# A change to a kernel

A Trainium2 kernel in raw Bass. Each change is traced through the code before it is run; then its result is given, and at the end why.

## The inputs

From the reference program:

~~~python
D_MODEL = 1024
BATCH = 1
SEQ = 512
DEPTH = 2
DEC_BATCH = 1
DEC_SEQ = 32
PAST_LEN = 256
CHUNK = 64
HEAD_DIM = 64
N_HEADS_A = 8
N_HEADS_B = 8
WIDTH_A = N_HEADS_A * HEAD_DIM
WIDTH_B = N_HEADS_B * HEAD_DIM
MIX_WIDTH = WIDTH_A + WIDTH_B
IDX_HEADS = 8
IDX_DIM = 64
TOPK_MAX = 256
Q_BLOCK = 128
N_BUCKETS = 32
T5_MAX_DISTANCE = 128
D_FF = 2816
CONV_WIDTH = 3
EPS = 1e-6
PROJ_SPLITS = (WIDTH_A, WIDTH_A, WIDTH_A, WIDTH_B, WIDTH_B, WIDTH_B, IDX_HEADS * IDX_DIM, IDX_DIM, IDX_HEADS)
PROJ_WIDTH = 3 * WIDTH_A + 3 * WIDTH_B + IDX_HEADS * IDX_DIM + IDX_DIM + IDX_HEADS
kernel_name = "hybrid_stickbreaking_dsa_convffn_step"
_drawn_inputs = setup_inputs
def setup_inputs(seed: int = 0) -> dict:
    key = jax.random.key(seed)
    ks = jax.random.split(key, 20)
    f32 = jnp.float32
    nrm = lambda k, shape, s=1.0: jax.random.normal(k, shape, f32) * s
    return {
        "x_prompt": nrm(ks[0], (BATCH, SEQ, D_MODEL)),
        "x_sample": nrm(ks[1], (DEC_BATCH, DEC_SEQ, D_MODEL)),
        "cache_a_k": nrm(ks[2], (DEPTH, DEC_BATCH, PAST_LEN, N_HEADS_A, HEAD_DIM)),
        "cache_a_v": nrm(ks[3], (DEPTH, DEC_BATCH, PAST_LEN, N_HEADS_A, HEAD_DIM)),
        "cache_b_k": nrm(ks[4], (DEPTH, DEC_BATCH, PAST_LEN, N_HEADS_B, HEAD_DIM)),
        "cache_b_v": nrm(ks[5], (DEPTH, DEC_BATCH, PAST_LEN, N_HEADS_B, HEAD_DIM)),
        "cache_idx_k": nrm(ks[6], (DEPTH, DEC_BATCH, PAST_LEN, IDX_DIM)),
        "state_ffn_conv": nrm(ks[7], (DEPTH, DEC_BATCH, CONV_WIDTH - 1, 2 * D_FF)),
        "rel_bias": nrm(ks[8], (N_BUCKETS, N_HEADS_B), 0.5),
        "norm1": 1.0 + nrm(ks[9], (DEPTH, D_MODEL), 0.01),
        "w_in": nrm(ks[10], (DEPTH, D_MODEL, PROJ_WIDTH), D_MODEL ** -0.5),
        "q_norm": 1.0 + nrm(ks[11], (DEPTH, HEAD_DIM), 0.01),
        "k_norm": 1.0 + nrm(ks[12], (DEPTH, HEAD_DIM), 0.01),
        "w_out": nrm(ks[13], (DEPTH, MIX_WIDTH, D_MODEL), MIX_WIDTH ** -0.5),
        "norm2": 1.0 + nrm(ks[14], (DEPTH, D_MODEL), 0.01),
        "w_up": nrm(ks[15], (DEPTH, D_MODEL, 2 * D_FF), D_MODEL ** -0.5),
        "conv_w": nrm(ks[16], (DEPTH, CONV_WIDTH, 2 * D_FF), CONV_WIDTH ** -0.5),
        "conv_b": nrm(ks[17], (DEPTH, 2 * D_FF), 0.01),
        "w_down": nrm(ks[18], (DEPTH, D_FF, D_MODEL), D_FF ** -0.5),
    }
def setup_inputs(seed=0):
    import zlib
    import numpy as np
    out = dict(_drawn_inputs(seed))
    spreads = {}
    factors = {'q_norm': 8.0, 'k_norm': 6.074, 'norm2': 3.924, 'conv_b': 4.445}
    for name, (base, spread) in spreads.items():
        noise = np.random.default_rng([zlib.crc32(name.encode()), seed]).standard_normal(out[name].shape)
        drawn = base * np.exp(spread * noise) if base else spread * noise
        out[name] = __import__('jax').numpy.asarray(drawn.astype(out[name].dtype))
    for name, factor in factors.items():
        out[name] = (out[name] * factor).astype(out[name].dtype)
    return out
~~~

## The kernel

This version passes the check below. Parts that the changes do not touch are left out, as marked.

~~~python
from contextlib import ExitStack
import math
import numpy as np
import concourse.bass as bass
from concourse import mybir
F32 = mybir.dt.float32
F32R = mybir.dt.float32r
BF16 = mybir.dt.bfloat16
ALU = mybir.AluOpType
ACT = mybir.ActivationFunctionType
P = 128
DM, SEQ, DEPTH, DEC, PAST = 1024, 512, 2, 32, 256
CHUNK, HD, NH, IDX_HEADS = 64, 64, 8, 8
DFF = 2816
EPS = 1e-6
N_BUCKETS, T5_MAX = 32, 128
TOK = SEQ + DEC
HALF = TOK // 2
KT = DM // P
PAIRS = NH // 2
QB = SEQ // P
KS = PAST + DEC
SKB = 3
TOPK_P = min(256, SEQ // 4)
TOPK_S = min(256, (PAST + DEC) // 4)
FT = DFF // P
PARTS = [8, 8, FT - 16]
UFT = 2 * FT
BIG = float(2.0 ** 100)
OUTSIDE = -3.0e38
TAKEN = -3.35e38
TAKEN_MAX = -3.2e38
EARLY = 3
AHEAD = KT - 2
X_CHUNKS = 4
LINE = 640
REL0 = 511
ZCAP = 40.0
COLS = [SEQ - c * P for c in range(QB)]
WOFF = [sum((b + 1) * P for b in range(c)) for c in range(QB + 1)]
def t5_bucket_of(rel):
    half, exact = N_BUCKETS // 2, N_BUCKETS // 4
    base = half if rel > 0 else 0
    n = abs(rel)
    if n < exact:
        return base + n
    large = exact + int(np.float32(np.log(np.float32(n / exact)) / np.float32(math.log(T5_MAX / exact)))
                        * np.float32(half - exact))
    return base + min(large, half - 1)
def constants():
    k, q = np.arange(P)[:, None], np.arange(P)[None, :]
    ident = (k == q)
    f = np.stack([ident, np.ones((P, P)), (k // HD == q // HD)]).astype(np.float32)
    neg = np.stack([-(k >= q).astype(np.float32), -np.ones((P, P))]).astype(np.float32)
    rep = (k % DEC == q % DEC) & (k < DEC)
    b = np.stack([ident, np.where(k >= q, -BIG, 0.0), rep]).astype(np.float32)
    hot = np.zeros((N_BUCKETS, LINE), np.float32)
    for r in range(LINE):
        hot[t5_bucket_of(r - REL0), r] = 1.0
    return f, neg, b, hot
class Events:
    def __init__(self, sem, keys, by=1):
        by_layer = keys if isinstance(keys, dict) else {l: keys for l in range(DEPTH)}
        self.sem = sem
        self.nth = {}
        for l in range(DEPTH):
            for k in by_layer[l]:
                assert (l, k) not in self.nth
                self.nth[(l, k)] = (len(self.nth) + 1) * by
        self.total = len(self.nth) * by
    def at(self, layer, key):
        return self.nth[(layer, key)]
    def last(self, layer, key):
        return self.nth[(layer - 1, key)]
def product(kind, i):
    return [("G", kind, i, 0), ("G", kind, i, 1)]
B_TILES = [(2 * p + e, b) for p in range(PAIRS) for b in range(QB) for e in range(2)] + [("s", 0), ("s", 1)]
# ... lines 78 to 81 left out
    def take():
        half = halves.pop(0)
        if half[3] == 1:
            leave.append(("E", *half[1:3]))
        return [half]
    def left():
        unit = leave.pop(0)
        if unit[1] in ("ak", "bv"):
            turn.append(("T", *unit[1:]))
        return [unit]
    def turned():
        return [turn.pop(0)] if turn else []
# ... lines 94 to 107 left out
def b_phase():
    n = len(B_TILES) // 2
    first, half, after = ({j: [] for j in range(n + 1)} for _ in range(3))
    for q in range(PAIRS - 1):
        p, j = q + 1, QB * q
        k = product("bk", p)
        first[j] += [("BR", j)]
        half[j] += (k[0:1] if q else []) + [("N", "bq", p), ("Y", "bq", p)]
        first[j + 1] += [("M", "bq", p), ("W", "bq", p), ("BR", j + 1)]
        half[j + 1] += [k[1], ("E", "bk", p)]
        after[j + 1] += [("S", "bk", p)]
        first[j + 2] += [("N", "bk", p), ("BR", j + 2), ("Y", "bk", p), ("M", "bk", p), ("W", "bk", p)]
        first[j + 3] += [("T", "bk", p - 1), ("BR", j + 3)]
        if p < PAIRS - 1:
            later = product("bq", p + 1)
            half[j + 2] += [later[0]]
            half[j + 3] += [later[1], ("E", "bq", p + 1)]
            after[j + 3] += [("S", "bq", p + 1)]
    last = QB * (PAIRS - 1)
    value = product("bv", PAIRS - 1)
    half[last - 2] += [value[0]]
    half[last] += [value[1], ("E", "bv", PAIRS - 1)]
    first[last + 1] += [("T", "bk", PAIRS - 1), ("T", "bv", PAIRS - 1)]
    half[last + 2] += [("G", "wo", 0, 0)]
    half[last + 4] += [("G", "wo", 1, 0)]
    for j in range(last, n):
        first[j] += [("BR", j)]
    for j in (0, 4, 4, 8, 8):
        first[j] += [("TOPK", 1)]
    for j in (3, 3, 7, 7):
        after[j] += [("TOPK", 1)]
    for p, j in enumerate((1, 1, 5, 9)):
        after[j] += [("QS", p)]
    for j in range(KT // 2):
        after[(9, 11, 11, 12)[j]] += [("O", j)]
    s = []
    for j in range(n + 1):
        if j < n:
            s += [("BL", j), ("BX", 2 * j), ("BX", 2 * j + 1)]
        s += first[j] + half[j]
        if j >= 2 and B_TILES[2 * j - 4][1] == QB - 1:
            s += [("BV", (j - 2) // QB)]
        if j:
            s += [("BT", 2 * j - 2), ("BT", 2 * j - 1)]
        s += after[j]
    s += [("BV", "s")]
    return s
def layer_steps(l):
    halves = product("ik", 0)
    norm = [("R", 1), ("Y", "R", 1), ("M", "R", 1), ("E", "ik", 0)]
    s = [("LK", "i"), halves[0], halves[1], ("LG",)]
    s += product("iq", 0) + norm if l == 0 else norm + product("iq", 0)
    s += [("E", "iq", 0)] + product("iq", 1) + [("E", "iq", 1), ("kci",), ("LK", "a"), ("T", "ik", 0), ("IDX", 0, 0)]
    for p, unit in enumerate((("iq", 2), ("iq", 3), ("av", 0))):
        halves = product(*unit)
        s += [halves[0], ("IDX", p, 1), halves[1], ("E", *unit), ("IDX", p + 1, 0)]
        if l == 0:
            s += [("tile", h) for h in ((0, 1, 2), (3, 4, 5), (6, 7))[p]]
    halves = product("av", 1)
    s += [("kc", "a"), ("LK", "b"), halves[0], ("IDX", PAIRS - 1, 1), halves[1]]
    s += [("T", "av", 0), ("E", "av", 1), ("TOPK", 1)]
    s += product("av", 2) + [("T", "av", 1), ("E", "av", 2), ("kc", "b"), ("LK", "p"), ("TOPK", 1)]
    s += product("aq", 0) + [("T", "av", 2), ("E", "aq", 0), ("TOPK", 1)] + product("ak", 0) + [("E", "ak", 0), ("TOPK", 1)]
    s += product("av", 3) + [("E", "av", 3), ("par",), ("TOPK", 1)]
    for st in a_phase():
        s.append(st)
        if l == 0 and st[0] == "AX" and st[1] < 2:
            s += [("strip", 2 * st[1]), ("strip", 2 * st[1] + 1)] + [("sbias", 4 * st[1] + i) for i in range(4)]
        if st == ("AP", NH - 1):
            s += [("strip", h) for h in range(NH // 2, NH)]
    s += b_phase()
    s += [("O", j) for j in range(KT // 2, KT)]
    s += [("G", "wo", 0, 1), ("E", "wo", 0), ("X", 2, 0), ("G", "wo", 1, 1), ("E", "wo", 1), ("X", 2, 1)]
    for m in range(2, KT):
        s += product("wo", m) + [("E", "wo", m), ("X", 2, m)]
    f = 0
    for part, n in enumerate(PARTS):
        for j in range(n):
            if f + j == 0:
                s += product("ua", 0) + [("R", 2), ("Y", "R", 2), ("M", "R", 2), ("E", "ua", 0)]
            elif j:
                s += product("ua", f + j) + [("E", "ua", f + j)]
            s += product("ug", f + j) + [("E", "ug", f + j)]
            if j < n - 1:
                s += [("F", f + j)]
        f += n
        last = part == len(PARTS) - 1
        if not last:
            s += product("ua", f) + [("F", f - 1), ("E", "ua", f)]
        else:
            s += [("F", f - 1)]
        down = [product("wd", part * KT + m) for m in range(KT)]
        if last:
            down[0:2] = [[down[0][0], down[1][0], down[0][1]], [down[1][1]]]
        for m in range(KT):
            s += down[m]
            if last and l == DEPTH - 1 and m:
                s += [("YT", m - 1)]
            s += [("E", "wd", part * KT + m)]
            if last and m < AHEAD:
                s += [("X", 1, m)] if l < DEPTH - 1 else []
            if last and m == 2:
                s += [("tail",)]
    return s
def schedule():
    bodies = [layer_steps(l) for l in range(DEPTH)]
    units = [st[1:3] for st in bodies[0] if st[0] == "G" and st[3] == 1]
# ... lines 215 to 222 left out
        for st in body:
# ... lines 224 to 232 left out
    return units, out
def ring_before(i, n, slots, total=None):
    if i >= slots:
        return True, i - slots
    return False, max(j for j in range(n) if j % slots == i % slots)
def trunk(nc, io, out):
    units, steps = schedule()
    NU = len(units)
    unit_no = {u: n for n, u in enumerate(units)}
    RAW, SPLIT = 2, 2
    def of_layers(wanted, name=lambda st: st):
        return {l: [name(st) for at, st in steps if at == l and wanted(st)] for l in range(DEPTH)}
# ... lines 245 to 251 left out
        early = ("G", "iq", 1)
# ... lines 253 to 265 left out
    with ctx:
        def sb(name, shape, dt=F32):
            return ctx.enter_context(nc.sbuf_tensor(name, shape, dt))
        def sem(name):
            return ctx.enter_context(nc.semaphore(name))
# ... lines 271 to 273 left out
        with ExitStack() as early:
            def eb(name, shape, dt=F32):
                return early.enter_context(nc.sbuf_tensor(name, shape, dt))
# ... lines 277 to 279 left out
        with ExitStack() as pro:
            x_nat = pro.enter_context(nc.sbuf_tensor("x_nat", [P, QB, DM], F32))
            xs_nat = pro.enter_context(nc.sbuf_tensor("xs_nat", [DEC, DM], F32))
        act_hi = sb("act_hi", [P, PARTS[0], TOK], F32R)
        act_lo = sb("act_lo", [P, PARTS[0], TOK], F32R)
        strip = sb("strip", [P, NH, SEQ])
        bias_s = sb("bias_s", [P, 2, KS])
        raw = sb("raw", [P, RAW, KT, P])
        w_hi = sb("w_hi", [P, SPLIT, KT, P], F32R)
        w_lo = sb("w_lo", [P, SPLIT, KT, P], F32R)
        q_t = sb("q_t", [P, 2, TOK])
        k_t = sb("k_t", [P, 2, TOK])
        ik_t = sb("ik_t", [P, TOK])
        iks_t = sb("iks_t", [P, KS])
        q_smp = sb("q_smp", [P, PAIRS, 2, DEC])
        ks_t = {"a": sb("ksa_t", [P, PAIRS, KS]), "b": sb("ksb_t", [P, PAIRS, KS])}
        vs_nat = {"a": sb("vsa", [P, SKB, NH * HD]), "b": sb("vsb", [P, SKB, NH * HD])}
        cache = sb("cache", [P, 2, NH * HD])
# ... lines 298 to 306 left out
        with ExitStack() as same:
            work = same.enter_context(nc.sbuf_tensor("work", [P, WOFF[QB]], F32))
# ... lines 309 to 331 left out
        U = TOK + 4
# ... lines 333 to 337 left out
        g_ps = [ctx.enter_context(nc.psum_tensor(f"g_ps{i}", [P, 2, 512], F32)) for i in range(2)]
        a_pair = [ctx.enter_context(nc.psum_tensor(f"a_ps{i}", [P, 2, 512], F32)) for i in range(2)]
        a_ps = [a_pair[i // 2][:, i % 2, :] for i in range(4)]
        slots = g_ps + a_pair
        def gslot(l, key):
            return slots[slot_of[(l, key)]]
        line_dram = nc.dram_tensor("bias_line", (NH, LINE), F32, kind="Internal").ap()
        turns_dram = nc.dram_tensor("bias_turns", (NH, P, LINE), F32, kind="Internal").ap()
        def ev(name, keys, by=1):
            return Events(sem(name), keys, by)
        def loaded_at(n):
            return 16 * (n // RAW + 1)
        loaded = [sem(f"loaded{i}") for i in range(RAW)]
        hi_done = sem("hi_done")
        lo_done = sem("lo_done")
        g_full = ev("g_full", ends)
        g_free = [ev(f"g_free{i}", {l: [key for at, key in slot_uses[i] if at == l] for l in range(DEPTH)}) for i in range(4)]
        par_in = ev("par_in", ["p"], 16 * 5)
        gains_in = ev("gains_in", ["g"], 32)
        cache_in = {k: ev("cache_in_" + k, ["k"], 32 if k == "i" else 16) for k in "abi"}
        vcache_in = {k: ev("vcache_in_" + k, ["v"], 16) for k in "ab"}
        x_keys = of_layers(lambda st: st[0] == "X")
# ... lines 360 to 371 left out
        t_done = ev("t_done", of_layers(lambda st: st[0] == "T"))
        rows_out = ev("rows_out", [("ik",)] + [(n, p) for n in ("ak", "bk") for p in range(PAIRS)], 32)
        v_out = ev("v_out", ["a", "b"], 48)
        ikdup = ev("ikdup", ["i"], 32)
        kc_done = ev("kc_done", ["i", "a", "b"])
        IB = QB + 1
        itiles = [(p, b, e) for p in range(PAIRS) for b in range(1, IB) for e in range(2)]
        def score_of(b):
            if b == QB:
                return score[0:DEC, WOFF[QB] - P:]
            return score[:, WOFF[b] - P:WOFF[b + 1] - P]
# ... lines 383 to 398 left out
        o_out = ev("o_out", [("a", p) for p in range(PAIRS)] + [("a", "s")] + [("b", p) for p in range(PAIRS)] + [("b", "s")])
        btiles = B_TILES
        bl_full = ev("bl_full", btiles)
        b_max = ev("b_max", btiles)
        b_exp = ev("b_exp", btiles)
        b_rcp = ev("b_rcp", list(range(len(btiles) // 2)))
        b_nrm = ev("b_nrm", btiles)
        bt_full = ev("bt_full", btiles)
        bt_out = ev("bt_out", btiles)
        o_hi = ev("o_hi", list(range(KT)))
        o_split = ev("o_split", list(range(KT)))
        c_tap = ev("c_tap", [(n, f) for f in range(FT) for n in ("ua", "ug")])
        c_done = ev("c_done", [(n, f) for f in range(FT) for n in ("ua", "ug")])
        silu = ev("silu", list(range(FT)))
        a_prod = ev("a_prod", list(range(FT)))
        a_hi = ev("a_hi", list(range(FT)))
        a_lo = ev("a_lo", list(range(FT)))
# ... lines 416 to 432 left out
        def gview(l, key, parts=P):
            return gslot(l, key)[0:parts, :, 0:HALF]
        def halves(ap):
            return ap.rearrange("p (a b) -> p a b", a=2)
        def unit_shape(n):
            kind, i = units[n]
            if kind == "ik":
                return KT, HD + IDX_HEADS
            if kind == "wd":
                return PARTS[i // KT], P
            return KT, P
        def unit_source(l, n):
# ... lines 445 to 455 left out
            else:
                W = NH * HD
# ... lines 458 to 463 left out
        def q_slot(kind, p):
            return q_use.index((kind, p)) % 2
        def k_slot(kind, p):
            return k_use.index((kind, p)) % 2
        def swap_of(kind, p):
            return strip[:, NH // 2 + (q_slot(kind, p) if kind == "aq" else 2 + k_slot(kind, p)), :]
        def rows_source(kind, p):
            if kind in ("av", "bv"):
                return (nraw, vb)[p % 2][:]
            return k_t[:, k_slot(kind, p), :]
        def z_view(c):
            bank, off = [(0, 0), (1, 0), (2, 0), (1, COLS[1])][c]
            return a_ps[bank][:, off:off + COLS[c]]
        def w_view(t, c):
            off = [0, 512, 1024, 512 + COLS[1]][c]
            return t[:, off:off + COLS[c]]
        ZB = [(0, 512), (512, 512), (1024, 256)]
        SPLIT_W = [512, COLS[1], 256]
        sp_hi = act_hi[:, PAIRS:KT, :].rearrange("p a b -> p (a b)")
        def relu_of(i):
            return prob[:, i % 4, :]
        def a_wts(h, j):
            o, w = ZB[j]
            if h % 2 == 0:
                return wts[:, o:o + w]
            return prob[:, j, 0:w]
        def bt_bank(i):
            t = btiles[i]
            if t[0] != "s" and t[1] < 2:
                return a_ps[2][:, (i % 2) * 256:(i % 2) * 256 + 256]
            return a_ps[2 + i % 2]
        def pair_weights(w, e, c):
            if w == "b":
                return w_view((wts, work)[e], c)
            bank, off = [(0, 0), (1, 0), (2, 0), (1, COLS[1])][c]
            return a_wts(e, bank)[:, off:off + COLS[c]]
        def prob_f(j):
            return prob[:].rearrange("p a b -> p (a b)")[:, 0:TOK] if j % 2 == 0 else nraw[:]
        def norm_raw(kind):
            return nraw[:] if kind == "bq" else o_t[:, KT - 1, :]
        sq_keys = [st for l, st in steps if st[0] == "S" and l == 0]
        def sq_slot(key):
            return sq[:, sq_keys.index(key) % 2, :]
        def x_high(act, which, j):
            act.activation(prob_f(j), x_t[:, j, :], ACT.Copy, scale=gains[:, which - 1, j:j + 1])
            act.drain()
            act.activation(h_hi[:, j, :], prob_f(j), ACT.Copy).then_inc(xg_done.sem, 1)
        def squares(dve, j):
            part, total = sq[:, 0, :], sq[:, 1, :]
            if j == 0:
                dve.tensor_tensor(total, x_t[:, 0, :], x_t[:, 0, :], ALU.mult)
            else:
                dve.tensor_tensor(part, x_t[:, j, :], x_t[:, j, :], ALU.mult)
                dve.drain()
                dve.tensor_tensor(total, total, part, ALU.add)
            dve.drain()
            if j == KT - 1:
                dve.sem_inc(sqx_done.sem, 1)
        def x_low(pool, j):
            pool.tensor_tensor(h_lo[:, j, :], prob_f(j), h_hi[:, j, :].bitcast(F32), ALU.subtract).then_inc(x_split.sem, 1)
        def norm_width(kind):
            return DM if kind == "R" else HD
        def total_of(l, key):
            return a_pair[0][:, :, 0:HALF] if key[0] == "R" else gview(l, ("N", *key))
        def freed(eng, l, key):
            eng.sem_inc(g_free[slot_of[(l, key)]].sem, 1)
        row_keys = [k for l, k in rows_out.nth if l == 0]
        def prev_rows(eng, l, kind, p):
            i = row_keys.index((kind, p) if kind != "ik" else ("ik",))
            if i:
                eng.wait_ge(rows_out.sem, rows_out.at(l, row_keys[i - 1]))
            else:
                if l:
                    eng.wait_ge(tail_out.sem, tail_out.last(l, "t"))
        def idx_blocks(half):
            return (range(1, 3), range(3, IB))[half]
        def idx_shape(b):
            return (b * P, (b + 1) * P, P) if b < QB else (SEQ, KS, DEC)
        def b_width(t):
            return KS if t[0] == "s" else (t[1] + 1) * P
        o_keys = [k for l, k in o_full.nth if l == 0]
        def o_high(j):
            return act_lo[:, (j + KT // 2) % KT, :]
        def f_place(f):
            part = 0
            while f >= PARTS[part]:
                f -= PARTS[part]
                part += 1
            return part, f
        def v_product(pe, l, w, p):
            if w == "b" or p == 0:
                pe.wait_ge(t_done.sem, t_done.at(l, ("T", w + "v", p if w == "b" else PAIRS - 1)))
            key = o_keys[o_keys.index((w, p)) - 1]
            if o_keys.index((w, p)):
                pe.wait_ge(o_out.sem, o_out.at(l, key))
            for c in range(QB):
                for e in range(2):
                    d = slice(e * HD, (e + 1) * HD)
                    mm = pe.matmul(a_ps[3][d, c * P:SEQ], v_nat[:, c, p * P + e * HD:p * P + (e + 1) * HD], pair_weights(w, e, c),
                                   start=(c == 0), stop=(c == QB - 1), skip_group_check=True)
            mm.then_inc(o_full.sem, 1)
        def sample_values(pe, w, at):
            for p in range(PAIRS):
                for kb in range(SKB):
                    r = P if kb < 2 else DEC
                    for e in range(2):
                        o = at(p, kb) + e * DEC
                        mm = pe.matmul(a_ps[3][e * HD:(e + 1) * HD, p * DEC:(p + 1) * DEC], vs_nat[w][0:r, kb, p * P + e * HD:p * P + (e + 1) * HD],
                                       wts[0:r, o:o + DEC], start=(kb == 0), stop=(kb == SKB - 1), skip_group_check=True)
            return mm
        def user_done(eng, l, kind, p):
            def w(e, key):
                eng.wait_ge(e.sem, e.at(l, key))
# ... lines 577 to 588 left out
        def q_free(eng, l, kind, p):
            same, m = ring_before(q_use.index((kind, p)), len(q_use), 2)
            if same or l:
                user_done(eng, l if same else l - 1, *q_use[m])
        def k_free(eng, l, kind, p):
            same, m = ring_before(k_use.index((kind, p)), len(k_use), 2)
            if same or l:
                user_done(eng, l if same else l - 1, *k_use[m])
        def topk_rounds(dve, l):
            prompt = [(P, score_of(b), excl[:, WOFF[b]:WOFF[b + 1]]) for b in range(1, QB)]
            sample = [(DEC, score_of(QB), excl_s[:])]
            if l:
                dve.wait_ge(bl_full.sem, bl_full.last(l, ("s", 1)))
            for b in range(1, QB):
                dve.memset(score_of(b)[0:CHUNK, b * P + CHUNK:(b + 1) * P], OUTSIDE)
# ... lines 604 to 619 left out
        def o_evac(dve, l, w, h):
            dve.wait_ge(o_full.sem, o_full.at(l, (w, h)))
            if (w, h) == ("a", 0):
                if l:
                    dve.wait_ge(g_full.sem, g_full.last(l, ("G", "wd", 3 * KT - 1)))
            t0 = 0 if w == "a" else PAIRS
            if h == "s":
                dve.tensor_copy(o_t[:, t0:t0 + PAIRS, SEQ:TOK], a_ps[3][:, 0:PAIRS * DEC].rearrange("p (t q) -> p t q", t=PAIRS))
            else:
                dve.tensor_copy(o_t[:, t0 + h, 0:SEQ], a_ps[3])
            dve.drain()
            dve.sem_inc(o_out.sem, 1)
        block = ctx.enter_context(nc.Block())
        @block.sync
        def _(sp):
# ... lines 635 to 645 left out
            for l, st in steps:
# ... lines 647 to 683 left out
                    sp.wait_ge(xg_done.sem, xg_done.at(l, ("X", 1, KT - 1)))
# ... lines 685 to 688 left out
                elif k == "LK":
# ... lines 690 to 708 left out
                    if l:
                        sp.wait_ge(o_out.sem, o_out.last(l, (w, "s")))
                    src = io["cache_a_v" if w == "a" else "cache_b_v"][l][0].rearrange("(t p) h d -> p t (h d)", p=P)
                    sp.dma_start(vs_nat[w][:, 0:2, :], src).then_inc(vcache_in[w].sem, 16)
                elif k == "E" and st[1] == "ik":
                    sp.wait_ge(e_done.sem, e_done.at(l, st))
                    sp.dma_start(ik_t[HD:P, :], ik_t[0:HD, :]).then_inc(ikdup.sem, 16)
                    sp.dma_start(iks_t[HD:P, PAST:KS], ik_t[0:HD, SEQ:TOK]).then_inc(ikdup.sem, 16)
                elif k == "G" and st[1] in ("aq", "ak") and st[3] == 1:
                    kind, p = st[1], st[2]
                    sp.wait_ge(e_done.sem, e_done.at(l, ("E", kind, p)))
# ... lines 720 to 727 left out
                elif k == "T":
# ... lines 729 to 737 left out
                    elif p == PAIRS - 1:
                        for t in range(2):
                            sp.dma_start(out["p_" + kind][l].rearrange("(t p) d -> p t d", p=P)[:, 2 * t:2 * t + 2, :], v_nat[:, 2 * t:2 * t + 2, :]).then_inc(v_out.sem, 16)
                        sp.dma_start(out["s_" + kind][l], vs_nat[kind[0]][0:DEC, 2, :]).then_inc(v_out.sem, 16)
                elif k == "tail":
                    sp.wait_ge(tail_nat_done.sem, tail_nat_done.at(l, "t"))
# ... lines 744 to 750 left out
        def _(act):
            act.wait_ge(pro_in, 112)
            act.wait_ge(pro_full, 1)
            act.activation(cache[0:NH, :, :].rearrange("p a b -> p (a b)")[:, 0:LINE].rearrange("p (a b) -> p a b", a=2),
                           g_ps[0][0:NH, :, 0:LINE // 2], ACT.Copy).then_inc(pro_bias, 1)
            act.wait_ge(pro_set, 1)
            act.preload_act_table_set("natural_log_exp_and_others")
            for l, st in steps:
                k = st[0]
                if k == "C":
                    n = st[1]
                    kt, c = unit_shape(n % NU)
                    act.wait_ge(loaded[n % RAW], loaded_at(n))
                    if n >= SPLIT:
                        before = n - SPLIT
                        act.wait_ge(g_full.sem, g_full.at(before // NU, ("G", *units[before % NU])))
                    act.activation(w_hi[:, n % SPLIT, 0:kt, 0:c], raw[:, n % RAW, 0:kt, 0:c], ACT.Copy).then_inc(hi_done, 1)
                elif k == "X":
                    _, which, j = st
                    i = x_order.index((l, st))
                    if which == 1 and l == 0:
                        act.wait_ge(pro_free, j + 1)
                    elif which == 1:
# ... lines 774 to 776 left out
                        act.wait_ge(g_full.sem, g_full.last(l, ("G", "ug", FT - 1)))
                    else:
                        act.wait_ge(gains_in.sem, gains_in.at(l, "g"))
                        act.wait_ge(x_new.sem, x_new.at(l, ("wo", j)))
                        act.wait_ge(g_full.sem, g_full.at(l, ("G", "bk", PAIRS - 1)))
                    if i >= 2:
# ... lines 783 to 785 left out
                    act.wait_ge(e_done.sem, e_done.at(l, ("E", st[1], st[2])))
# ... lines 787 to 800 left out
                elif k == "T":
# ... lines 802 to 804 left out
                    if kind in ("av", "bv"):
                        cols = slice(p * P, (p + 1) * P)
                        if p == 0 and kind == "av":
                            if l:
                                act.wait_ge(g_full.sem, g_full.last(l, ("G", "wd", 3 * KT - 1)))
                            if l:
                                act.wait_ge(v_out.sem, v_out.last(l, "b"))
                        if kind == "bv":
                            act.wait_ge(o_full.sem, o_full.at(l, ("a", p)))
                            act.wait_ge(v_out.sem, v_out.at(l, "a"))
                        act.activation(v_nat[:, :, cols], g[:, 0, :].rearrange("p (t c) -> p t c", t=QB), ACT.Copy)
                        if p == 0:
# ... lines 817 to 853 left out
                elif k == "AP":
                    h = st[1]
                    for j in (1, 2, 0):
                        o, w = ZB[j][0], SPLIT_W[j]
                        act.wait_ge(a_sp.sem, a_sp.at(l, (h, j)))
                        if h == 0 and j == 1:
                            if l:
                                act.wait_ge(g_full.sem, g_full.last(l, ("G", "wd", 3 * KT - 1)))
                        act.activation(sp_hi[:, o:o + w], work[:, o:o + w], ACT.Copy).then_inc(s_hi.sem, 1)
                elif k == "AX":
                    h = st[1]
# ... lines 865 to 890 left out
                elif k == "BT":
# ... lines 892 to 895 left out
                    if t[0] == "s":
                        act.activation(wts[:, t[1] * 384:t[1] * 384 + 256], src[:, 0:256], ACT.Copy)
                        act.activation(wts[0:DEC, t[1] * 384 + 256:t[1] * 384 + 384], src[0:DEC, 256:384], ACT.Copy).then_inc(bt_out.sem, 1)
                    else:
                        b = t[1]
# ... lines 901 to 903 left out
                        ins = act.activation(dst, src[:, 0:n * P].rearrange("p (c q) -> p c q", q=P), ACT.Copy)
                        if b == QB - 1:
                            ins = act.activation(w_view(dest, b), src[:, b * P:(b + 1) * P], ACT.Copy)
                        ins.then_inc(bt_out.sem, 1)
                elif k == "O":
                    j = st[1]
                    act.wait_ge(o_out.sem, o_out.at(l, ("a" if j < PAIRS else "b", "s")))
                    if j == 0:
                        act.wait_ge(tk_done.sem, tk_done.at(l, "s"))
                    if j == PAIRS:
                        act.wait_ge(v_out.sem, v_out.at(l, "b"))
                    act.activation(o_high(j), o_t[:, j, :], ACT.Copy).then_inc(o_hi.sem, 1)
                elif k == "QS":
                    pair = st[1]
                    act.wait_ge(r_done.sem, r_done.at(l, ("bq", pair)))
                    act.wait_ge(o_full.sem, o_full.at(l, ("a", "s")))
                    for e in range(2):
                        r = slice(e * HD, (e + 1) * HD)
                        act.activation(q_smp[r, pair, e, :], q_t[r, q_slot("bq", pair), SEQ:TOK], ACT.Copy)
# ... lines 923 to 935 left out
                elif k == "F":
# ... lines 937 to 946 left out
                    if j == 0:
                        if part:
                            act.wait_ge(g_full.sem, g_full.at(l, ("G", "wd", part * KT - 1)))
                        else:
                            act.wait_ge(g_full.sem, g_full.at(l, ("G", "wo", KT - 1)))
                    for lo, src in ((0, cbuf["ua"][:, 0:SEQ]), (SEQ, cbuf["ua"][:, SEQ + 2:U - 2])):
                        ins = act.activation(act_hi[:, j, lo:lo + (SEQ if lo == 0 else DEC)], src, ACT.Copy)
# ... lines 954 to 973 left out
        def _(pe):
# ... lines 975 to 987 left out
            for l, st in steps:
                k = st[0]
                if st[:3] in used:
                    g = gslot(l, st[:3])
                    if not (k == "G" and st[3] == 1):
# ... lines 993 to 998 left out
                        elif slot == 3 and first:
                            pe.wait_ge(o_out.sem, o_out.at(l, ("b", "s")))
                            pe.wait_ge(bt_out.sem, bt_out.at(l, ("s", 1)))
                        elif slot == 3 and turn == 0:
                            pe.wait_ge(pro_free, KT)
                        elif turn:
                            pe.wait_ge(g_free[slot].sem, g_free[slot].at(*mine[turn - 1]))
                if k == "G":
                    n = unit_no[(st[1], st[2])]
                    kind, i = units[n]
                    kt, c = unit_shape(n)
                    s = (l * NU + n) % SPLIT
                    if st[3] == 0:
                        pe.wait_ge(lo_done, l * NU + n + 1)
                    for j in range(st[3] * kt // 2, (st[3] + 1) * kt // 2):
                        xh, xl = h_hi[:, j, :], h_lo[:, j, :]
                        if kind == "ik":
                            pe.wait_ge(x_split.sem, x_split.at(l, ("X", 1, j)))
                        if (kind, i) == ("ua", 0):
                            pe.wait_ge(x_split.sem, x_split.at(l, ("X", 2, j)))
                        if kind == "wd":
                            xh, xl = act_hi[:, j, :], act_lo[:, j, :]
                            if i % KT == 0:
                                pe.wait_ge(a_lo.sem, a_lo.at(l, sum(PARTS[:i // KT]) + j))
                        if kind == "wo":
                            xh, xl = o_high(j), act_hi[:, j, :]
                            if i < 2:
                                pe.wait_ge(o_split.sem, o_split.at(l, j))
                        for a in range(2):
                            mov = slice(a * HALF, (a + 1) * HALF)
                            pe.matmul(g[0:c, a, 0:HALF], w_hi[:, s, j, 0:c], xh[:, mov], start=(j == 0), stop=False)
                            pe.matmul(g[0:c, a, 0:HALF], w_hi[:, s, j, 0:c], xl[:, mov], start=False, stop=False)
                        for a in range(2):
                            mov = slice(a * HALF, (a + 1) * HALF)
                            mm = pe.matmul(g[0:c, a, 0:HALF], w_lo[:, s, j, 0:c], xh[:, mov], start=False, stop=(j == kt - 1))
                    if st[3] == 1:
                        mm.then_inc(g_full.sem, 1)
                elif k == "par":
                    pe.wait_ge(par_in.sem, par_in.at(l, "p"))
                    for i in range(6):
                        mm = pe.transpose(g[:, 0, i * UFT:(i + 1) * UFT], par_nat[:, i, :], ident[0:UFT, 0:UFT])
                    mm.then_inc(g_full.sem, 1)
                elif k == "kc":
                    pe.wait_ge(cache_in[st[1]].sem, cache_in[st[1]].at(l, "k"))
# ... lines 1043 to 1068 left out
                elif k == "T":
# ... lines 1070 to 1073 left out
                        pe.wait_ge(e_done.sem, e_done.at(l, ("E", kind, p)))
                    c = HD + IDX_HEADS if kind == "ik" else P
                    src = rows_source(kind, p)[0:c]
                    for t in range(QB):
                        pe.transpose(g[:, 0, t * P:t * P + c], src[:, t * P:(t + 1) * P], ident[0:c, 0:c])
                    pe.transpose(g[0:DEC, 1, 0:c], src[:, SEQ:TOK], ident[0:c, 0:c]).then_inc(g_full.sem, 1)
                elif k == "tail":
                    pe.wait_ge(a_hi.sem, a_hi.at(l, FT - 1))
# ... lines 1082 to 1084 left out
                elif k == "IDX":
                    p = st[1]
                    pe.wait_ge(e_done.sem, e_done.at(l, ("E", "iq", p)))
                    if st[1:] == (0, 0):
                        pe.wait_ge(ikdup.sem, ikdup.at(l, "i"))
                        pe.wait_ge(kc_done.sem, kc_done.at(l, "i"))
                        if l:
                            pe.wait_ge(o_out.sem, o_out.last(l, ("b", "s")))
                        pe.wait_ge(v_done.sem, v_done.at(l, ("R", 1)))
                        if l:
                            pe.wait_ge(g_free[3].sem, g_free[3].last(l, slot_last[(3, l - 1)]))
                        else:
                            pe.wait_ge(g_free[3].sem, g_free[3].at(l, ("G", "iq", 1)))
                    for b in idx_blocks(st[2]):
                        q0, w, nq = idx_shape(b)
                        for e in range(2):
# ... lines 1101 to 1104 left out
                            keys = ik_t[r, 0:w] if b < QB else iks_t[r, 0:w]
                            pe.matmul(a_ps[i % 4][0:nq, 0:w], q_t[r, q_slot("iq", p), q0:q0 + nq], keys, start=True, stop=True).then_inc(i_full.sem, 1)
                elif k == "AZ":
                    h = st[1]
                    p, e = divmod(h, 2)
                    pe.wait_ge(e_done.sem, e_done.at(l, ("E", "ak", p)))
# ... lines 1111 to 1244 left out
        def _(dve):
# ... lines 1246 to 1257 left out
            for l, st in steps:
# ... lines 1259 to 1332 left out
                    dve.wait_ge(g_full.sem, g_full.at(l, ("G", kind, p)))
# ... lines 1334 to 1350 left out
                            dve.wait_ge(x_split.sem, x_split.at(l, ("X", 1, KT - 1)))
# ... lines 1352 to 1355 left out
                        dve.tensor_tensor(halves(dst), gview(l, ("G", kind, p), c), halves(rstd[0:c, :]), ALU.mult)
# ... lines 1357 to 1359 left out
                            dve.tensor_tensor(halves(ik_t[0:HD, :]), gview(l, ("G", kind, p), HD), halves(rstd[0:HD, :]), ALU.mult)
# ... lines 1361 to 1367 left out
                            dve.wait_ge(sq_done.sem, sq_done.at(l, sq_keys[sq_keys.index(("S", kind, p)) - 1]))
# ... lines 1369 to 1419 left out
                                    dve.wait_ge(g_full.sem, g_full.last(l, ("G", "wd", 3 * KT - 1)))
# ... lines 1421 to 1431 left out
                elif k == "AZ":
# ... lines 1433 to 1439 left out
                    for j in (1, 2, 0):
                        o, w = ZB[j]
                        dve.tensor_scalar(work[:, o:o + w], a_ps[j][:, 0:w], ZCAP, None, ALU.min).then_inc(a_min.sem, 1)
                elif k == "AP":
                    h = st[1]
# ... lines 1445 to 1448 left out
                    dve.wait_ge(s_hi.sem, s_hi.at(l, (h, 0)))
                    dve.tensor_tensor(sp_lo[:, 0:SPLIT_W[0]], work[:, 0:SPLIT_W[0]], sp_hi[:, 0:SPLIT_W[0]].bitcast(F32), ALU.subtract).then_inc(s_lo0.sem, 1)
                elif k == "ASZ":
                    dve.wait_ge(az_full.sem, az_full.at(l, "s"))
                    dve.wait_ge(as_full.sem, as_full.at(l, NH - 1))
                    views = ((P, 0, 512, a_ps[0]), (DEC, 512, 256, a_ps[1]))
                    for j, (r, o, w, z) in enumerate(views):
                        dve.tensor_scalar(work[0:r, o:o + w], z[0:r, 0:w], ZCAP, None, ALU.min).then_inc(a_min.sem, 1)
                elif k == "ASP":
                    views = ((P, 0, 512, a_ps[0]), (DEC, 512, 256, a_ps[1]))
# ... lines 1459 to 1465 left out
                elif k == "BL":
# ... lines 1467 to 1470 left out
                    for i in (2 * st[1], 2 * st[1] + 1):
                        t = btiles[i]
                        w = b_width(t)
                        dve.wait_ge(bl_full.sem, bl_full.at(l, t))
                        if i >= 4:
                            dve.wait_ge(bt_full.sem, bt_full.at(l, btiles[i - 4]))
                        else:
                            dve.wait_ge(x_split.sem, x_split.at(l, ("X", 1, KT - 1)))
# ... lines 1479 to 1482 left out
                        dve.drain()
                        dve.tensor_scalar(stat[:, i % 4, 1:2], stat[:, i % 4, 0:1], -1.0, None, ALU.mult).then_inc(b_max.sem, 1)
                elif k == "BR":
                    j = st[1]
# ... lines 1487 to 1489 left out
                elif k == "BV":
                    o_evac(dve, l, "b", st[1])
                elif k == "O":
                    j = st[1]
                    dve.wait_ge(o_hi.sem, o_hi.at(l, j))
                    dve.tensor_tensor(act_hi[:, j, :], o_t[:, j, :], o_high(j).bitcast(F32), ALU.subtract).then_inc(o_split.sem, 1)
        @block.gpsimd
        def _(pool):
            for l, st in steps:
                k = st[0]
                if k == "C":
                    n = st[1]
                    kt, c = unit_shape(n % NU)
                    pool.wait_ge(hi_done, n + 1)
                    s = n % SPLIT
                    pool.tensor_tensor(w_lo[:, s, 0:kt, 0:c], raw[:, n % RAW, 0:kt, 0:c], w_hi[:, s, 0:kt, 0:c].bitcast(F32), ALU.subtract).then_inc(lo_done, 1)
                elif k == "X":
                    pool.wait_ge(xg_done.sem, xg_done.at(l, st))
                    x_low(pool, st[2])
                elif k == "AP":
                    h = st[1]
                    for j in (1, 2):
                        o, w = ZB[j][0], SPLIT_W[j]
                        pool.wait_ge(s_hi.sem, s_hi.at(l, (h, j)))
                        pool.tensor_tensor(sp_lo[:, o:o + w], work[:, o:o + w], sp_hi[:, o:o + w].bitcast(F32), ALU.subtract).then_inc(s_lo.sem, 1)
                elif k == "BR":
                    pool.wait_ge(b_rcp.sem, b_rcp.at(l, st[1]))
                    for i in (2 * st[1], 2 * st[1] + 1):
                        w = b_width(btiles[i])
                        pool.tensor_scalar(prob[:, i % 4, 0:w], prob[:, i % 4, 0:w], stat[:, i % 4, 3:4], 1.0, ALU.mult, ALU.mult).then_inc(b_nrm.sem, 1)
_OUT = [("y_p", (1, SEQ, DM)), ("y_s", (1, DEC, DM)),
        ("p_ak", (DEPTH, 1, SEQ, NH, HD)), ("p_av", (DEPTH, 1, SEQ, NH, HD)),
# ... lines 1522 to 1526 left out
def kernel(**inputs):
# ... lines 1528 to 1539 left out
    for name, a in data.items():
        arrays["in_" + name] = a
        io[name] = nc.dram_tensor("in_" + name, a.shape, mybir.dt.from_np(a.dtype), kind="ExternalInput").ap()
    out = {}
    for name, shape in _OUT:
        ap = nc.dram_tensor("out_" + name, shape, F32, kind="ExternalOutput").ap()
# ... lines 1546 to 1556 left out
~~~

## The check

Each version is built for the chip and then run in the instruction-level simulator with its race detector on. The run must end, and the outputs must be finite and agree with the reference within bounds. A version can fail by a data race, a semaphore race, a deadlock, NaN or inf, wrong values, a read of memory that it has not written, or a refusal by the build. The simulator fills memory that was never written with NaN and refuses most reads of bytes that still belong to an earlier tile.

## Change 1, to the kernel above

~~~diff
--- before.py
+++ after.py
@@ -129,7 +129,8 @@
     half[last] += [value[1], ("E", "bv", PAIRS - 1)]
     first[last + 1] += [("T", "bk", PAIRS - 1), ("T", "bv", PAIRS - 1)]
     half[last + 2] += [("G", "wo", 0, 0)]
-    half[last + 4] += [("G", "wo", 1, 0)]
+    half[last + 4] += [("G", "wo", 1, 0)] + [("OP", j) for j in range(KT // 2, KT - 1)]
+    after[last + 4] += [("C1", "wo", 2), ("C1", "wo", 3), ("WP", 0, KT // 2), ("WP", 0, KT // 2 + 1)]
     for j in range(last, n):
         first[j] += [("BR", j)]
     for j in (0, 4, 4, 8, 8):
@@ -150,7 +151,7 @@
         if j:
             s += [("BT", 2 * j - 2), ("BT", 2 * j - 1)]
         s += after[j]
-    s += [("BV", "s")]
+    s += [("WP", 0, KT - 2), ("OP", KT - 1), ("BV", "s"), ("OS",), ("WP", 0, KT - 1)] + [("WP", 1, j) for j in range(KT // 2, KT // 2 + 2)]
     return s
 def layer_steps(l):
     halves = product("ik", 0)
@@ -176,8 +177,7 @@
         if st == ("AP", NH - 1):
             s += [("strip", h) for h in range(NH // 2, NH)]
     s += b_phase()
-    s += [("O", j) for j in range(KT // 2, KT)]
-    s += [("G", "wo", 0, 1), ("E", "wo", 0), ("X", 2, 0), ("G", "wo", 1, 1), ("E", "wo", 1), ("X", 2, 1)]
+    s += [("G", "wo", 0, 1), ("E", "wo", 0), ("X", 2, 0)] + [("WP", 1, j) for j in range(KT // 2 + 2, KT)] + [("G", "wo", 1, 1), ("E", "wo", 1), ("X", 2, 1)]
     for m in range(2, KT):
         s += product("wo", m) + [("E", "wo", m), ("X", 2, m)]
     f = 0
@@ -350,6 +350,10 @@
         loaded = [sem(f"loaded{i}") for i in range(RAW)]
         hi_done = sem("hi_done")
         lo_done = sem("lo_done")
+        halved = [("wo", 2), ("wo", 3)]
+        hi_half = ev("hi_half", halved)
+        lo_half = ev("lo_half", halved)
+        wo_half = ev("wo_half", [0, 1])
         g_full = ev("g_full", ends)
         g_free = [ev(f"g_free{i}", {l: [key for at, key in slot_uses[i] if at == l] for l in range(DEPTH)}) for i in range(4)]
         par_in = ev("par_in", ["p"], 16 * 5)
@@ -405,8 +409,12 @@
         b_nrm = ev("b_nrm", btiles)
         bt_full = ev("bt_full", btiles)
         bt_out = ev("bt_out", btiles)
-        o_hi = ev("o_hi", list(range(KT)))
-        o_split = ev("o_split", list(range(KT)))
+        o_hi = ev("o_hi", list(range(KT // 2)))
+        o_split = ev("o_split", list(range(KT // 2)))
+        op_hi = ev("op_hi", list(range(KT // 2, KT)))
+        op_split = ev("op_split", list(range(KT // 2, KT)))
+        os_hi = ev("os_hi", ["s"])
+        os_split = ev("os_split", ["s"])
         c_tap = ev("c_tap", [(n, f) for f in range(FT) for n in ("ua", "ug")])
         c_done = ev("c_done", [(n, f) for f in range(FT) for n in ("ua", "ug")])
         silu = ev("silu", list(range(FT)))
@@ -544,6 +552,15 @@
         o_keys = [k for l, k in o_full.nth if l == 0]
         def o_high(j):
             return act_lo[:, (j + KT // 2) % KT, :]
+        def o_smp(t, high):
+            return act_lo[:, 0:KT // 2, SEQ:TOK] if high else t[:, KT // 2:KT, SEQ:TOK]
+        def late_tiles(n):
+            kt = unit_shape(n % NU)[0]
+            return kt // 2 if units[n % NU] in halved else 0
+        def w_part(t, ring, n, half):
+            kt, c = unit_shape(n % NU)
+            ks = slice(0, kt // 2) if half else slice(late_tiles(n), kt)
+            return t[:, n % ring, ks, 0:c]
         def f_place(f):
             part = 0
             while f >= PARTS[part]:
@@ -764,7 +781,12 @@
                     if n >= SPLIT:
                         before = n - SPLIT
                         act.wait_ge(g_full.sem, g_full.at(before // NU, ("G", *units[before % NU])))
-                    act.activation(w_hi[:, n % SPLIT, 0:kt, 0:c], raw[:, n % RAW, 0:kt, 0:c], ACT.Copy).then_inc(hi_done, 1)
+                    act.activation(w_part(w_hi, SPLIT, n, False), w_part(raw, RAW, n, False), ACT.Copy).then_inc(hi_done, 1)
+                elif k == "C1":
+                    n = l * NU + unit_no[st[1:]]
+                    act.wait_ge(loaded[n % RAW], loaded_at(n))
+                    act.wait_ge(wo_half.sem, wo_half.at(l, st[2] - SPLIT))
+                    act.activation(w_part(w_hi, SPLIT, n, True), w_part(raw, RAW, n, True), ACT.Copy).then_inc(hi_half.sem, 1)
                 elif k == "X":
                     _, which, j = st
                     i = x_order.index((l, st))
@@ -907,12 +929,17 @@
                         ins.then_inc(bt_out.sem, 1)
                 elif k == "O":
                     j = st[1]
-                    act.wait_ge(o_out.sem, o_out.at(l, ("a" if j < PAIRS else "b", "s")))
+                    act.wait_ge(o_out.sem, o_out.at(l, ("a", "s")))
                     if j == 0:
                         act.wait_ge(tk_done.sem, tk_done.at(l, "s"))
-                    if j == PAIRS:
-                        act.wait_ge(v_out.sem, v_out.at(l, "b"))
                     act.activation(o_high(j), o_t[:, j, :], ACT.Copy).then_inc(o_hi.sem, 1)
+                elif k == "OP":
+                    j = st[1]
+                    act.wait_ge(o_out.sem, o_out.at(l, ("b", j - PAIRS)))
+                    act.activation(o_high(j)[:, 0:SEQ], o_t[:, j, 0:SEQ], ACT.Copy).then_inc(op_hi.sem, 1)
+                elif k == "OS":
+                    act.wait_ge(o_out.sem, o_out.at(l, ("b", "s")))
+                    act.activation(o_smp(None, True), o_smp(o_t, False), ACT.Copy).then_inc(os_hi.sem, 1)
                 elif k == "QS":
                     pair = st[1]
                     act.wait_ge(r_done.sem, r_done.at(l, ("bq", pair)))
@@ -1008,8 +1035,13 @@
                     kind, i = units[n]
                     kt, c = unit_shape(n)
                     s = (l * NU + n) % SPLIT
-                    if st[3] == 0:
+                    if st[3] == 0 and (kind, i) in halved:
+                        pe.wait_ge(lo_half.sem, lo_half.at(l, (kind, i)))
+                    elif st[3] == 0 or (kind, i) in halved:
                         pe.wait_ge(lo_done, l * NU + n + 1)
+                    early = kind == "wo" and i < 2
+                    if early and st[3] == 1:
+                        pe.wait_ge(os_split.sem, os_split.at(l, "s"))
                     for j in range(st[3] * kt // 2, (st[3] + 1) * kt // 2):
                         xh, xl = h_hi[:, j, :], h_lo[:, j, :]
                         if kind == "ik":
@@ -1022,17 +1054,29 @@
                                 pe.wait_ge(a_lo.sem, a_lo.at(l, sum(PARTS[:i // KT]) + j))
                         if kind == "wo":
                             xh, xl = o_high(j), act_hi[:, j, :]
-                            if i < 2:
+                            if i < 2 and j < KT // 2:
                                 pe.wait_ge(o_split.sem, o_split.at(l, j))
-                        for a in range(2):
+                        sides = (1,) if early and st[3] == 1 else (0, 1)
+                        for a in sides:
                             mov = slice(a * HALF, (a + 1) * HALF)
                             pe.matmul(g[0:c, a, 0:HALF], w_hi[:, s, j, 0:c], xh[:, mov], start=(j == 0), stop=False)
                             pe.matmul(g[0:c, a, 0:HALF], w_hi[:, s, j, 0:c], xl[:, mov], start=False, stop=False)
-                        for a in range(2):
+                        for a in sides:
                             mov = slice(a * HALF, (a + 1) * HALF)
                             mm = pe.matmul(g[0:c, a, 0:HALF], w_lo[:, s, j, 0:c], xh[:, mov], start=False, stop=(j == kt - 1))
                     if st[3] == 1:
                         mm.then_inc(g_full.sem, 1)
+                    elif early:
+                        mm.then_inc(wo_half.sem, 1)
+                elif k == "WP":
+                    i, j = st[1], st[2]
+                    s = (l * NU + unit_no[("wo", i)]) % SPLIT
+                    z = gslot(l, ("G", "wo", i))[:, 0, 0:HALF]
+                    xh, xl = o_high(j)[:, 0:HALF], act_hi[:, j, 0:HALF]
+                    pe.wait_ge(op_split.sem, op_split.at(l, j))
+                    pe.matmul(z, w_hi[:, s, j, 0:P], xh, start=False, stop=False)
+                    pe.matmul(z, w_hi[:, s, j, 0:P], xl, start=False, stop=False)
+                    pe.matmul(z, w_lo[:, s, j, 0:P], xh, start=False, stop=(j == KT - 1))
                 elif k == "par":
                     pe.wait_ge(par_in.sem, par_in.at(l, "p"))
                     for i in range(6):
@@ -1493,6 +1537,15 @@
                     j = st[1]
                     dve.wait_ge(o_hi.sem, o_hi.at(l, j))
                     dve.tensor_tensor(act_hi[:, j, :], o_t[:, j, :], o_high(j).bitcast(F32), ALU.subtract).then_inc(o_split.sem, 1)
+                elif k == "OP":
+                    j = st[1]
+                    dve.wait_ge(op_hi.sem, op_hi.at(l, j))
+                    if j == PAIRS:
+                        dve.wait_ge(v_out.sem, v_out.at(l, "b"))
+                    dve.tensor_tensor(act_hi[:, j, 0:SEQ], o_t[:, j, 0:SEQ], o_high(j)[:, 0:SEQ].bitcast(F32), ALU.subtract).then_inc(op_split.sem, 1)
+                elif k == "OS":
+                    dve.wait_ge(os_hi.sem, os_hi.at(l, "s"))
+                    dve.tensor_tensor(o_smp(act_hi, False), o_smp(o_t, False), o_smp(None, True).bitcast(F32), ALU.subtract).then_inc(os_split.sem, 1)
         @block.gpsimd
         def _(pool):
             for l, st in steps:
@@ -1502,7 +1555,11 @@
                     kt, c = unit_shape(n % NU)
                     pool.wait_ge(hi_done, n + 1)
                     s = n % SPLIT
-                    pool.tensor_tensor(w_lo[:, s, 0:kt, 0:c], raw[:, n % RAW, 0:kt, 0:c], w_hi[:, s, 0:kt, 0:c].bitcast(F32), ALU.subtract).then_inc(lo_done, 1)
+                    pool.tensor_tensor(w_part(w_lo, SPLIT, n, False), w_part(raw, RAW, n, False), w_part(w_hi, SPLIT, n, False).bitcast(F32), ALU.subtract).then_inc(lo_done, 1)
+                elif k == "C1":
+                    n = l * NU + unit_no[st[1:]]
+                    pool.wait_ge(hi_half.sem, hi_half.at(l, st[1:]))
+                    pool.tensor_tensor(w_part(w_lo, SPLIT, n, True), w_part(raw, RAW, n, True), w_part(w_hi, SPLIT, n, True).bitcast(F32), ALU.subtract).then_inc(lo_half.sem, 1)
                 elif k == "X":
                     pool.wait_ge(xg_done.sem, xg_done.at(l, st))
                     x_low(pool, st[2])
~~~

### Trace

1. Hunks in order.
 - `b_phase` adds `("OP", 4..6)` in `half[last + 4]`, and `C1` and `WP 0` (j = 4, 5) in `after[last + 4]`. Its tail becomes WP 0 6, OP 7, BV s, OS, WP 0 7, WP 1 4, WP 1 5.
 - `layer_steps` drops `O 4..7` and puts `WP 1 6..7` before the second half of `wo 1`.
 - New semaphores: hi_half, lo_half, wo_half, op_hi, op_split, os_hi, os_split. o_hi and o_split shrink to 4 events.
 - Helpers `o_smp`, `late_tiles`, `w_part` touch act_lo, act_hi, o_t, w_hi, w_lo and raw.
 - ACT: C split in halves, C1, O, OP, OS. The wait on `v_out "b"` leaves ACT.
 - PE: lo_half, os_split, `sides`, wo_half, WP.
 - DVE: OP (which takes the `v_out "b"` wait) and OS. Pool: C, C1.

2. When does OP run? `B_TILES` has 4·4·2 + 2 = 34 entries, so n = 17 and last = QB·3 = 12. `half[16]` therefore carries G wo 1 0 and OP 4, 5, 6. `BV p` is emitted where `B_TILES[2j-4][1] == 3`, so j - 2 = 4p + 3: j = 5, 9, 13, 17. BV 3 comes in trip 17, after OP 4..6. OP 7 follows BV 3 in the tail, and its wait on o_out ("b", 3) is met by then, so no cycle there.

3. Sources of OP. OP 4 waits `o_out.at(l, ("b", 0))`, OP 5 ("b", 1), OP 6 ("b", 2), produced at j = 5, 9 and 13. Columns 0:512 of `o_t[:, j]` are complete. The 32 sample columns come from BV s, and OS waits on ("b", "s"). The sources are sound.

4. Accumulation of wo 0. Its first half runs j = 0..3 on both sides, with `start=(j == 0)`. WP adds j = 4..7 on bank side 0, with `stop` at j = 7. The second half takes `sides = (1,)`. Side 0 covers tokens 0..271, all below 512, so OP data suffices. Side 1 covers 272..543 and needs the sample columns, hence `os_split`; os_split follows every op_split in DVE order, with OP 7 before OS. Each product appears once. For wo 1, WP 4..5 sit in the tail and 6..7 before its second half. This closes.

5. Weight halves. Units wo 2 and wo 3 share SPLIT slots with wo 0 and wo 1. C1 writes tiles 0..3 after `wo_half.at(l, st[2] - SPLIT)`, which the last matmul of that first half increments, and matmuls complete in program order. WP and the second half read tiles 4..7 only, and C writes those after `g_full` of the predecessor. PE reads wo 2's first half after lo_half and its second after lo_done. `hi_done` and `lo_done` still step once per unit. Reloading raw depends on waits in lines left out; pool queues C1 before C if the schedule keeps the printed order. No fault is printed here.

6. Destination of OP: `o_high(j) = act_lo[:, (j + 4) % 8]`, so OP 4, 5, 6 write act_lo slots 0, 1, 2. Does anything live there? The old code waited on `v_out.at(l, "b")` at `j == PAIRS`, before the first write of those slots. v_out counts the DMAs that read `v_nat` (and one of `vs_nat`). The ACT step T av 0 also waits, before writing v_nat, for the previous layer's last `wd` product, whose moving operands are act_hi and act_lo. That suggests v_nat shares their bytes. The `early` stack closes before act_hi is allocated, and its three tensors are in lines left out.

7. Where could v_nat lie? It needs 4·512·4 = 8192 bytes. act_hi spans 0..17408 and act_lo 17408..34816, relative, at 2176 bytes a slot. The O steps 0..3 at trips 9..12 write act_hi slots 0..3 (0..8704) and act_lo slots 4..7 (26112..34816) while v_nat still serves pairs 2 and 3, so v_nat is not there. `sp_hi` uses 8704..13824 during the A heads, when v_nat serves the A products, so it is not there either. That leaves 13824..26112. Any 8192-byte run inside it covers 17920..22016, that is, bytes of act_lo slots 0, 1 and 2. If v_nat shares the pair at all, it lies under OP's writes.

8. Who still reads v_nat in trip 16? `v_product(pe, l, "b", 3)` reads `v_nat[:, c, 384:512]` and needs trip 17's weights. The sync DMAs for T bv 3, issued from trip 13 on, read `v_nat[:, 2*t:2*t + 2, :]`. ACT's OP waits only on o_out ("b", 0..2). Neither the DMAs nor the last product gates it.

9. Does the moved wait close that? DVE does `if j == PAIRS: dve.wait_ge(v_out...)` after `op_hi`, so ACT has already written act_lo slot 0. For OP 4 the wait guards only the act_hi write. OP 5 and 6 on ACT do not wait for DVE. A DMA's data is known to be read once its completion semaphore is full, by the Trainium skill's DMA page; no such wait precedes the ACT write. The product is worse placed: OP precedes BT 30 and 31 on ACT, and their bt_out feeds the PE, so the last pair would multiply rounded o values instead of v.

10. Operand legality. WP's free width is 272, output within one bank; OP, OS and C1 use SBUF operands on ACT, DVE and Pool with partition start 0. The OS view is [128, 4, 32] on both sides. Nothing to refuse here.

11. Sample path: OS writes `act_lo[:, 0:4, 512:544]` after BV s, when the prompt product of v is past, and `vs_nat` is a separate buffer. It closes for the product.

12. Forecast. The accumulation and the weight halves hold. The weak point is the ACT write of `o_high(4..6)`, stripped of its `v_out` wait and moved ahead of the last v product. With the placement that the printed waits imply, it conflicts with the output DMAs of v_nat, which nothing orders: a data race expected first, with wrong values of pair 3 behind it. The uncertainty is the unseen allocation of v_nat.

Verdict before the run: it fails with a data race (chance of passing: 24 in 100).

### Result

The version failed with a data race.

~~~text
RaceCondition: Single-core race (core 0)
WRITE(act_lo) without proper synchronization with prior op READ(v_nat) that updates v_out to 64, but this WRITE only waited on v_out >= 48. The prior op is SDMA packets on HWDGE queue of SP (qSPDynamicHW) engines 0,1,2,3,4,5,6,7,8,9,10,11,12,13,14,15 (#121 on engine 0).
Prior Instruction I-264 :  SP DMACopy wait:S[t_done]>=17 out=[dt.float32@out_p_bv_set:[[512, 128], [65536, 2], [1, 512]]] in=[dt.float32@v_nat_set:[[2048, 128], [512, 2], [1, 512]]] queue=qSPDynamicHW mode=Copy oob_is_err=True cce_op=AluOpType.bypass single_packet=False ant_dge_precooked=True  update:S[v_out]+=16
Current Instruction I-1526 : ACT Activation wait:S[o_out]>=6 out=[dt.float32r@act_lo_set:[[4352, 128], [1, 512]]] in=[dt.float32@o_t_set+2176:[[4352, 128], [1, 512]], 0, 1, 0] func=ActivationFunctionType.Copy  update:S[op_hi]++1
~~~

## Trying a fix

Steps 8 and 9 found it. I-1526 is OP 4: `o_out` 6 is ("b", 0), `o_t` offset 2176 is slot 4. I-264 raises `v_out` from 48 to 64; "b" needs 96. ACT needs that wait, and OP must follow `BV` 3.

~~~diff
--- before.py
+++ after.py
@@ -130,6 +130,6 @@
     first[last + 1] += [("T", "bk", PAIRS - 1), ("T", "bv", PAIRS - 1)]
     half[last + 2] += [("G", "wo", 0, 0)]
-    half[last + 4] += [("G", "wo", 1, 0)] + [("OP", j) for j in range(KT // 2, KT - 1)]
-    after[last + 4] += [("C1", "wo", 2), ("C1", "wo", 3), ("WP", 0, KT // 2), ("WP", 0, KT // 2 + 1)]
+    half[last + 4] += [("G", "wo", 1, 0)]
+    after[last + 4] += [("C1", "wo", 2), ("C1", "wo", 3)]
     for j in range(last, n):
         first[j] += [("BR", j)]
@@ -152,5 +152,6 @@
             s += [("BT", 2 * j - 2), ("BT", 2 * j - 1)]
         s += after[j]
-    s += [("WP", 0, KT - 2), ("OP", KT - 1), ("BV", "s"), ("OS",), ("WP", 0, KT - 1)] + [("WP", 1, j) for j in range(KT // 2, KT // 2 + 2)]
+    s += [("OP", j) for j in range(KT // 2, KT)] + [("WP", 0, j) for j in range(KT // 2, KT - 1)]
+    s += [("BV", "s"), ("OS",), ("WP", 0, KT - 1)] + [("WP", 1, j) for j in range(KT // 2, KT // 2 + 2)]
     return s
 def layer_steps(l):
@@ -936,5 +937,7 @@
                 elif k == "OP":
                     j = st[1]
-                    act.wait_ge(o_out.sem, o_out.at(l, ("b", j - PAIRS)))
+                    act.wait_ge(o_out.sem, o_out.at(l, ("b", PAIRS - 1)))
+                    if j == PAIRS:
+                        act.wait_ge(v_out.sem, v_out.at(l, "b"))
                     act.activation(o_high(j)[:, 0:SEQ], o_t[:, j, 0:SEQ], ACT.Copy).then_inc(op_hi.sem, 1)
                 elif k == "OS":
~~~

ACT now rounds only after the last prompt product (`o_out` ("b", 3)) and all three DMAs (`v_out` "b") have finished. `OP` and `WP` follow `BV` 3 in every engine's order, so no wait points forward, and prompt tiles still precede `BV` s. Event counts and memory stay the same. The remaining risk is a second fault in the split weight halves or in left-out waits, which the first race could have hidden; a pass is likely. Chance of passing: 80 in 100.

The patched version passed the check.

The run confirms that the check accepts the wait on `v_out` together with the later `OP` steps; neither was tried alone, and the patched version was not run on a chip. It cures the fault: the DMAs and the last product both finish with `v_nat` before `act_lo` is overwritten. It gives up running `OP` 4 to 6 and `WP 0` 4 and 5 in trip 16. The DVE wait on `v_out` is now redundant.

## Why change 1 failed

By the Trainium skill's DMA page, only the full completion count shows that a DMA's data movement is done. Before the change ACT waited `v_out.at(l, "b")` at `j == PAIRS`, and `O` 4 to 7 waited for `o_out` ("b", "s"), so the last v product came first too. The change kept neither wait ahead of `OP` 4 to 6 on ACT.

A chip would be harmed: the DMA may export overwritten rows, and that product would read overwritten v (not run).

The trace in hindsight. Steps 6 to 9 decided it. Step 8 is false in "needs trip 17's weights": `BT` 30 and 31 are 2j - 2 and 2j - 1 for j = 16, so trip 16 makes them, as step 9 assumes; `BV` 3, which evacuates the product, follows in trip 17.

Step 7 rested on the left-out allocation of `v_nat`; the message settles that it overlaps `act_lo` slot 0. The second fault of step 9, the overwritten operand of the last product, is met in the patched version by the wait of `OP` 4 to 6 on `o_out` ("b", 3); they had to move behind `BT` 30 and 31 on ACT, or that wait could never be met. Steps 4 and 5 fit the pass, which keeps the accumulation and the weight halves.

To carry over. When a write is moved earlier and its wait goes to another engine, check that the wait still precedes the first write to the shared bytes, and list every reader of the buffer under them, output DMAs and later matmuls alike.
